# Wider column chunks for the expert MLP: two-piece up-projections, activation and down-projection of the MoE layer

A Trainium2 kernel in Tile, reviewed for correctness before it was run.

## The reference

~~~python
import jax, jax.numpy as jnp
from jax import lax
import numpy as np
D_MODEL = 1024
BATCH = 1
SEQ = 256
DEPTH = 2
HGRN_HEADS = 8
HGRN_EXPAND = 128
HGRN_VDIM = 128
HGRN_KEY_WIDTH = HGRN_HEADS * HGRN_EXPAND
HGRN_VAL_WIDTH = HGRN_HEADS * HGRN_VDIM
HGRN_SCALE = HGRN_EXPAND ** -0.5
CHUNK = 64
F_MIN = 1e-6
CONV_CH = D_MODEL
CONV_K = 3
D_FF = 2816
N_EXPERTS = 8
TOP_K = 2
EPS = 1e-6
N_DENSE = (DEPTH + 1) // 2
N_MOE = DEPTH // 2
IN_SPLITS = (HGRN_KEY_WIDTH, HGRN_KEY_WIDTH, HGRN_VAL_WIDTH, HGRN_VAL_WIDTH,
             CONV_CH, CONV_CH, CONV_CH, D_MODEL, D_MODEL)
IN_WIDTH = sum(IN_SPLITS)
kernel_name = "hgrn2_shortconv_gated_merge_moe"
def rms_norm(x, w):
    xf = x.astype(jnp.float32)
    y = xf * lax.rsqrt(jnp.mean(xf * xf, axis=-1, keepdims=True) + EPS)
    return (y * w.astype(jnp.float32)).astype(x.dtype)
def split_projection(h, w):
    outs = []
    start = 0
    for width in IN_SPLITS:
        outs.append(jnp.einsum('bsd,de->bse', h, w[:, start:start + width]))
        start += width
    return outs
def hgrn2_chunk_recurrence(q, k, v, log_f):
    bsz, seq, nh, kd = q.shape
    vd = v.shape[-1]
    n_chunks = seq // CHUNK
    def to_chunks(t):
        return t.reshape(bsz, n_chunks, CHUNK, nh, t.shape[-1]).transpose(1, 0, 3, 2, 4)
    causal = jnp.tril(jnp.ones((CHUNK, CHUNK), dtype=bool))[:, :, None]
    def step(state, inp):
        qc, kc, vc, gc = inp
        cum = jnp.cumsum(gc, axis=2)
        diff = cum[:, :, :, None, :] - cum[:, :, None, :, :]
        decay = jnp.where(causal, jnp.exp(jnp.where(causal, diff, 0.0)), 0.0)
        scores = jnp.einsum('bhtk,bhtsk,bhsk->bhts', qc, decay, kc)
        o = (jnp.einsum('bhts,bhsv->bhtv', scores, vc)
             + jnp.einsum('bhtk,bhkv->bhtv', qc * jnp.exp(cum), state))
        last = cum[:, :, -1:, :]
        state = (jnp.exp(last[:, :, 0, :])[..., None] * state
                 + jnp.einsum('bhsk,bhsv->bhkv', kc * jnp.exp(last - cum), vc))
        return state, o
    s0 = jnp.zeros((bsz, nh, kd, vd), jnp.float32)
    _, o = lax.scan(step, s0, (to_chunks(q), to_chunks(k), to_chunks(v), to_chunks(log_f)))
    return o.transpose(1, 0, 3, 2, 4).reshape(bsz, seq, nh, vd)
def hybrid_mixer(h, w_in, lb, g_norm_w, conv_w, w_proj_hgrn, w_proj_conv, w_out):
    bsz, seq, _ = h.shape
    q, f_logit, i_in, g_out, b_gate, c_gate, u, gate_a, gate_b = split_projection(h, w_in)
    def heads(t):
        return t.reshape(bsz, seq, HGRN_HEADS, -1).astype(jnp.float32)
    z = heads(f_logit)
    lbh = lb.astype(jnp.float32).reshape(HGRN_HEADS, HGRN_EXPAND)
    f = lbh + (1.0 - lbh) * jax.nn.sigmoid(z)
    log_f = jnp.log(jnp.maximum(f, F_MIN))
    k = (1.0 - lbh) * jax.nn.sigmoid(-z)
    qh = jax.nn.silu(heads(q)) * HGRN_SCALE
    o = hgrn2_chunk_recurrence(qh, k, heads(i_in), log_f)
    o = rms_norm(o, g_norm_w) * jax.nn.silu(heads(g_out))
    y_a = jnp.einsum('bse,ed->bsd', o.reshape(bsz, seq, HGRN_VAL_WIDTH).astype(h.dtype), w_proj_hgrn)
    v = b_gate * u
    vp = jnp.pad(v, ((0, 0), (CONV_K - 1, 0), (0, 0)))
    conv = conv_w[0] * vp[:, 0:seq, :]
    for j in range(1, CONV_K):
        conv = conv + conv_w[j] * vp[:, j:j + seq, :]
    y_b = jnp.einsum('bse,ed->bsd', c_gate * conv, w_proj_conv)
    merged = jax.nn.sigmoid(gate_a) * y_a + jax.nn.sigmoid(gate_b) * y_b
    return jnp.einsum('bsd,de->bse', merged, w_out)
def swiglu(h, w1, w3, w2):
    a = jnp.einsum('bsd,df->bsf', h, w1)
    b = jnp.einsum('bsd,df->bsf', h, w3)
    return jnp.einsum('bsf,fd->bsd', jax.nn.silu(a) * b, w2)
def moe_swiglu(h, router_w, w1, w3, w2):
    bsz, seq, d = h.shape
    t = h.reshape(bsz * seq, d)
    logits = jnp.einsum('td,de->te', t, router_w).astype(jnp.float32)
    top_vals, top_idx = lax.top_k(logits, TOP_K)
    top_w = jax.nn.softmax(top_vals, axis=-1)
    gates = jnp.sum(jax.nn.one_hot(top_idx, N_EXPERTS, dtype=jnp.float32) * top_w[..., None], axis=1)
    gates = gates.astype(h.dtype)
    out = jnp.zeros_like(t)
    for e in range(N_EXPERTS):
        a = t @ w1[e]
        b = t @ w3[e]
        out = out + gates[:, e:e + 1] * ((jax.nn.silu(a) * b) @ w2[e])
    return out.reshape(bsz, seq, d)
def setup_inputs(seed: int = 0) -> dict:
    key = jax.random.key(seed)
    ks = jax.random.split(key, 20)
    nrm = lambda k, shape, fan_in: jax.random.normal(k, shape, jnp.float32) * (fan_in ** -0.5)
    gain = lambda k, shape: 1.0 + 0.05 * jax.random.normal(k, shape, jnp.float32)
    return {
        "x": jax.random.normal(ks[0], (BATCH, SEQ, D_MODEL), jnp.float32),
        "w_in": nrm(ks[1], (DEPTH, D_MODEL, IN_WIDTH), D_MODEL),
        "lower_bounds": 0.1 * jax.random.normal(ks[2], (DEPTH, HGRN_KEY_WIDTH), jnp.float32),
        "hgrn_norm_w": gain(ks[3], (DEPTH, HGRN_VDIM)),
        "conv_w": nrm(ks[4], (DEPTH, CONV_K, CONV_CH), CONV_K),
        "w_proj_hgrn": nrm(ks[5], (DEPTH, HGRN_VAL_WIDTH, D_MODEL), HGRN_VAL_WIDTH),
        "w_proj_conv": nrm(ks[6], (DEPTH, CONV_CH, D_MODEL), CONV_CH),
        "w_out": nrm(ks[7], (DEPTH, D_MODEL, D_MODEL), D_MODEL),
        "norm_mix": gain(ks[8], (DEPTH, D_MODEL)),
        "norm_ffn": gain(ks[9], (DEPTH, D_MODEL)),
        "dense_w1": nrm(ks[10], (N_DENSE, D_MODEL, D_FF), D_MODEL),
        "dense_w3": nrm(ks[11], (N_DENSE, D_MODEL, D_FF), D_MODEL),
        "dense_w2": nrm(ks[12], (N_DENSE, D_FF, D_MODEL), D_FF),
        "router_w": nrm(ks[13], (N_MOE, D_MODEL, N_EXPERTS), D_MODEL),
        "expert_w1": nrm(ks[14], (N_MOE, N_EXPERTS, D_MODEL, D_FF), D_MODEL),
        "expert_w3": nrm(ks[15], (N_MOE, N_EXPERTS, D_MODEL, D_FF), D_MODEL),
        "expert_w2": nrm(ks[16], (N_MOE, N_EXPERTS, D_FF, D_MODEL), D_FF),
        "final_norm": gain(ks[17], (D_MODEL,)),
    }
def reference(x, w_in, lower_bounds, hgrn_norm_w, conv_w, w_proj_hgrn, w_proj_conv, w_out,
              norm_mix, norm_ffn, dense_w1, dense_w3, dense_w2, router_w,
              expert_w1, expert_w3, expert_w2, final_norm):
    lb_soft = jax.nn.softmax(lower_bounds.astype(jnp.float32), axis=0)
    lb_all = jnp.cumsum(lb_soft, axis=0) - lb_soft[0]
    for layer in range(DEPTH):
        h = rms_norm(x, norm_mix[layer])
        x = x + hybrid_mixer(h, w_in[layer], lb_all[layer], hgrn_norm_w[layer], conv_w[layer],
                             w_proj_hgrn[layer], w_proj_conv[layer], w_out[layer])
        h = rms_norm(x, norm_ffn[layer])
        if layer % 2 == 0:
            j = layer // 2
            x = x + swiglu(h, dense_w1[j], dense_w3[j], dense_w2[j])
        else:
            j = layer // 2
            x = x + moe_swiglu(h, router_w[j], expert_w1[j], expert_w3[j], expert_w2[j])
    return rms_norm(x, final_norm)
_drawn_inputs = setup_inputs
def setup_inputs(seed=0):
    import zlib
    import numpy as np
    out = dict(_drawn_inputs(seed))
    spreads = {}
    factors = {'lower_bounds': 4.987}
    for name, (base, spread) in spreads.items():
        noise = np.random.default_rng([zlib.crc32(name.encode()), seed]).standard_normal(out[name].shape)
        drawn = base * np.exp(spread * noise) if base else spread * noise
        out[name] = __import__('jax').numpy.asarray(drawn.astype(out[name].dtype))
    for name, factor in factors.items():
        out[name] = (out[name] * factor).astype(out[name].dtype)
    return out
~~~

## The kernel before

This version passed the check below.

Parts that the change does not touch are left out, as marked.

~~~python
from collections import deque
from contextlib import ExitStack, nullcontext
import concourse.bass as bass
import concourse.tile as tile
from concourse import mybir
from concourse._compat import with_exitstack
from concourse.masks import make_identity
F32 = mybir.dt.float32
F32R = mybir.dt.float32r
I32 = mybir.dt.int32
AF = mybir.ActivationFunctionType
ALU = mybir.AluOpType
AX = mybir.AxisListType
D = 1024
KT = D // 128
S = 256
TT = S // 128
H = 8
NL = 2
FF = 2816
NE = 8
EPS = 1e-6
F_MIN = 1e-6
QSCALE = 128 ** -0.5
FCH = [(c, min(512, FF - c)) for c in range(0, FF, 512)]
@with_exitstack
def trunk_kernel(ctx: ExitStack, tc: tile.TileContext, x, w_in, lower_bounds, hgrn_norm_w, conv_w,
                 w_proj_hgrn, w_proj_conv, w_out, norm_mix, norm_ffn, dense_w1, dense_w3,
                 dense_w2, router_w, expert_w1, expert_w3, expert_w2, final_norm, out):
    nc = tc.nc
    PS = bass.MemoryType.PSUM
    consts = ctx.enter_context(tc.tile_pool(name="consts", bufs=1))
    raws = ctx.enter_context(tc.tile_pool(name="raws", bufs=4))
    his = ctx.enter_context(tc.tile_pool(name="his", bufs=3))
    los = ctx.enter_context(tc.tile_pool(name="los", bufs=2))
    big = ctx.enter_context(tc.tile_pool(name="big", bufs=1))
    small = ctx.enter_context(tc.tile_pool(name="small", bufs=2))
    psum = ctx.enter_context(tc.tile_pool(name="psum", bufs=2, space=PS))
    def bc_row(ap1d, n):
        return bass.AP(tensor=ap1d.tensor, offset=ap1d.offset, ap=[[0, 128], [1, n]])
    def split(src, hi, lo):
        nc.scalar.activation(hi, src, AF.Copy)
        nc.vector.tensor_tensor(lo, src, hi.bitcast(F32), op=ALU.subtract)
    ring = {"raw": deque([None] * 4), "lo": deque([None]), "fine": 0, "order": []}
    def more(*tags):
        ring["raw"].extend(tags)
    def less(*tags):
        for tag in tags:
            if tag in ring["raw"]:
                ring["raw"].remove(tag)
    def from_ring(kind, pool, shape, dt):
        tag = ring[kind][0]
        ring[kind].rotate(-1)
        if tag is None:
            return pool.tile(shape, dt, tag=kind, name="w" + kind)
        return big.tile(shape, dt, tag=tag, name="w" + kind)
    def wload(src2d, k0, nk, c0, ncol):
        ap = src2d[k0 * 128:(k0 + nk) * 128, c0:c0 + ncol].rearrange("(k p) c -> p k c", p=128)
        r = from_ring("raw", raws, [128, nk, ncol], F32)
        nc.sync.dma_start(r, ap)
        hi = his.tile([128, nk, ncol], F32R, tag="hi", name="whi")
        lo = from_ring("lo", los, [128, nk, ncol], F32R)
        order = ring["order"].pop(0) if ring["order"] else (None, None)
        step = 512 if ring["fine"] else nk * ncol
        ring["fine"] = max(ring["fine"] - 1, 0)
        rf, hf, lf = (a.rearrange("p k c -> p (k c)") for a in (r, hi, lo))
        for k in range(0, nk * ncol, step):
# ... lines 68 to 70 left out
            with behind(order[1]):
                nc.vector.tensor_tensor(lf[:, ks], rf[:, ks], hf[:, ks].bitcast(F32), op=ALU.subtract)
        return hi, lo
    def behind(ins):
        return nullcontext() if ins is None else tc.issue_after(ins.ins)
    def ORDER(a, d):
        return [(None, None), (None, None), (None, d), (a, d)]
    beside = []
    def tick():
        while beside:
            try:
                next(beside[0])
                return
            except StopIteration:
                beside.pop(0)
# ... lines 86 to 88 left out
    def mm_cols(src2d, c0, ncol, hh, hl, after={}):
        nct = ncol // 128
        ps = psum.tile([128, nct, S], F32, tag="mm", name="psb")
        nh = (KT * ncol + 2047) // 2048
        per = KT // nh
        for half in range(nh):
            wh, wl = wload(src2d, half * per, per, c0, ncol)
            for k in range(per):
                kt = half * per + k
                for ct in range(nct):
                    cs = slice(ct * 128, ct * 128 + 128)
                    first = kt == 0 and ct % 2 == 0
                    last = kt == KT - 1
                    o = ps[:, ct, :]
                    nc.tensor.matmul(o, wh[:, k, cs], hh[:, kt, :], start=first, stop=False,
                                     skip_group_check=True)
                    nc.tensor.matmul(o, wh[:, k, cs], hl[:, kt, :], start=False, stop=False,
                                     skip_group_check=True)
                    nc.tensor.matmul(o, wl[:, k, cs], hh[:, kt, :], start=False, stop=last,
                                     skip_group_check=True)
                for step in after.get(kt, ()):
                    step()
            tick()
        return ps
    def mm_toks(src2d, c0, hh, hl, after={}):
        ps = psum.tile([128, TT, 512], F32, tag="mm", name="psa")
        for half in range(2):
            wh, wl = wload(src2d, half * 4, 4, c0, 512)
            for k in range(4):
                kt = half * 4 + k
                for t in range(TT):
                    ts = slice(t * 128, t * 128 + 128)
                    o = ps[:, t, :]
                    nc.tensor.matmul(o, hh[:, kt, ts], wh[:, k, :], start=kt == 0, stop=False)
                    nc.tensor.matmul(o, hh[:, kt, ts], wl[:, k, :], start=False, stop=False)
                    nc.tensor.matmul(o, hl[:, kt, ts], wh[:, k, :], start=False, stop=kt == KT - 1)
                for step in after.get(kt, ()):
                    step()
            tick()
        return ps
    xt = consts.tile([128, TT, D], F32, name="xt")
    xsrc = x[0].rearrange("(t p) d -> p t d", p=128)
    prow = [consts.tile([n, 128], F32, name="prow") for n in (16, 80)]
    MIX, FFN_, CONV, LB, PEND = 0, 16, 32, 80, 96
# ... lines 133 to 138 left out
    ident = consts.tile([128, 128], F32, name="ident")
    make_identity(nc, ident)
    mhalf = consts.tile([128, 2 * H], F32, name="mhalf")
    nc.vector.memset(mhalf, -0.5)
    msq = consts.tile([128, 2, TT], F32, name="msq")
    rstd = consts.tile([128, TT], F32, name="rstd")
    def square(t, dh, tag="st11"):
        cs = slice(dh * 512, dh * 512 + 512)
        nc.scalar.activation(big.tile([128, 512], F32, tag=tag, name="junk"), xt[:, t, cs], AF.Square, scale=1.0 / 32,
                             accum_out=msq[:, dh, t:t + 1])
    def make_rstd(ts=slice(0, TT)):
        r = rstd[:, ts]
        nc.vector.scalar_tensor_tensor(r, msq[:, 0, ts], EPS, msq[:, 1, ts], op0=ALU.add, op1=ALU.add)
        nc.gpsimd.tensor_tensor(r, r, mhalf[:, ts], op=ALU.pow)
    def big8(tag, shape, dt=F32):
        return big.tile(shape, dt, tag=tag, name=tag)
    pcol = consts.tile([128, PEND], F32, name="pcol")
    def params(i, c0, n):
        pcp = psum.tile([128, 512], F32, tag="mm", name="pcp")
        nc.tensor.transpose(pcp[:, 0:n], prow[i], ident[0:n, 0:n])
        nc.vector.tensor_copy(pcol[:, c0:c0 + n], pcp[:, 0:n])
    params(0, MIX, 16)
    def to_cols(src, tags):
        hh, hl = (big8(tag, [128, KT, S], F32R) for tag in tags)
        for j in range(KT // 2):
            ps = transposed(src, j)
            split(ps, hh[:, 2 * j:2 * j + 2, :], hl[:, 2 * j:2 * j + 2, :])
        return hh, hl
    def transposed(src, j):
        ps = psum.tile([128, 2, S], F32, tag="so"[j % 2], name="pst")
        for i in range(2):
            kt = 2 * j + i
            for t in range(TT):
                nc.tensor.transpose(ps[:, i, t * 128:t * 128 + 128], src[:, t, kt * 128:kt * 128 + 128], ident)
        return ps
    def scaled_split(src, wcol, hi, lo):
        nc.scalar.activation(hi, src, AF.Copy, scale=wcol)
        return nc.vector.scalar_tensor_tensor(lo, src, wcol, hi.bitcast(F32), op0=ALU.mult, op1=ALU.subtract)
    cur = {}
    def cols(w, half):
        if half == 0:
            cur["x"] = [big8(tag, [128, KT, S], F32R) for tag in ("hlA", "hlB")]
        hh, hl = cur["x"]
        for j in range(half * 2, half * 2 + 2):
            ps = transposed(xt, j)
            for i in range(2):
                kt = 2 * j + i
                scaled_split(ps[:, i, :], pcol[:, w + kt:w + kt + 1], hh[:, kt, :], hl[:, kt, :])
    rbc = consts.tile([128, S], F32, name="rbc")
    def make_rbc():
        make_rstd()
        dg = big.tile([128, S], F32, tag="st00", name="dg")
        for t in range(TT):
            nc.vector.tensor_scalar(dg[:, t * 128:t * 128 + 128], ident, rstd[:, t:t + 1], None, op0=ALU.mult)
        ps = psum.tile([128, S], F32, tag="o", name="prb")
        nc.tensor.matmul(ps, ones, dg, start=True, stop=True)
        nc.vector.tensor_copy(rbc, ps)
    def by_rbc(out, src):
        n = src.shape[1]
        return nc.vector.tensor_tensor(out, src, rbc[:, None, :].to_broadcast([128, n, S]), op=ALU.mult)
    ones = consts.tile([128, 128], F32, name="ones")
    nc.gpsimd.memset(ones, 1.0)
    cols(MIX, 0)
    cols(MIX, 1)
    lb = consts.tile([128, NL, H], F32, name="lb")
    om = consts.tile([128, NL, H], F32, name="om")
    def bounds():
        l0, l1 = pcol[:, LB:LB + 8], pcol[:, LB + 8:PEND]
        sm = consts.tile([128, 6, H], F32, name="sm")
# ... lines 208 to 220 left out
    lt = consts.tile([128, NE, NE], F32, name="lt")
    nc.gpsimd.memset(lt, 1.0)
    nc.gpsimd.affine_select(out=lt, in_=lt, pattern=[[1, NE], [-1, NE]], compare_op=ALU.is_ge,
                            fill=0.0, base=-1, channel_multiplier=0)
    up = consts.tile([128, 128], F32, name="up")
    nc.gpsimd.memset(up, 1.0)
    nc.gpsimd.affine_select(out=up, in_=up, pattern=[[1, 128]], compare_op=ALU.is_ge, fill=0.0,
                            base=-1, channel_multiplier=-1)
    iota = consts.tile([128, 128], F32, name="iota")
    nc.gpsimd.iota(iota, pattern=[[1, 128]], base=0, channel_multiplier=0,
                   allow_small_or_imprecise_dtypes=True)
    wbf = consts.tile([128, D], F32, name="wbf")
    nc.gpsimd.dma_start(wbf, bc_row(final_norm, D))
    bmask = consts.tile([128, 32, 4], F32, name="bmask")
    nc.gpsimd.memset(bmask, 1.0)
    nc.gpsimd.affine_select(out=bmask, in_=bmask, pattern=[[-4, 32], [0, 4]], compare_op=ALU.is_ge,
                            fill=0.0, base=0, channel_multiplier=1)
    nc.gpsimd.affine_select(out=bmask, in_=bmask, pattern=[[4, 32], [1, 4]], compare_op=ALU.is_ge,
                            fill=0.0, base=0, channel_multiplier=-1)
    levels = [4, 8, 16, 32, 64]
    masks = {}
    for m in levels[:3]:
        mk = consts.tile([128, 64 // m, m], F32, name=f"mask{m}")
        nc.gpsimd.memset(mk, 1.0)
        nc.gpsimd.affine_select(out=mk, in_=mk, pattern=[[-2 * m, 64 // m], [0, m]],
                                compare_op=ALU.is_ge, fill=0.0, base=0, channel_multiplier=1)
        nc.gpsimd.affine_select(out=mk, in_=mk, pattern=[[2 * m, 64 // m], [0, m]],
                                compare_op=ALU.is_ge, fill=0.0, base=m - 1, channel_multiplier=-1)
        masks[m] = mk
    def scores(fc, kk, qq, st):
        mul = lambda o, a, b: nc.vector.tensor_tensor(o, a, b, op=ALU.mult)
        rc = big8("bu", [128, 2, 1024])
        for g in range(2):
# ... lines 254 to 267 left out
            for t in range(TT):
                ts = slice(t * 128, t * 128 + 128)
                ps = psum.tile([128, 4, 128], F32, tag="s", name="psd")
# ... lines 271 to 281 left out
            for m in levels:
                nb = 64 // m
                for t in range(TT):
                    ps = psum.tile([128, 4, nb, m], F32, tag="s", name="psl")
# ... lines 286 to 310 left out
            ps = psum.tile([128, 4, 128], F32, tag="s", name="psx")
# ... lines 312 to 316 left out
    def readout(st, v, gw, on):
        oss = small.tile([128, TT * H], F32, tag="oss", name="oss")
        orr = small.tile([128, TT * H], F32, tag="orr", name="orr")
        for t in range(TT):
            for g in range(2):
                ps = psum.tile([128, 4, 128], F32, tag="o", name="pso")
# ... lines 323 to 346 left out
    def route_start(l):
        rw = consts.tile([128, KT, NE], F32, name="rw")
# ... lines 349 to 356 left out
        moe_ps["pl"] = psum.tile([128, TT, NE], F32, tag="o", name="pl")
        for name in ("lg", "rank", "sel", "posm"):
            moe_ps[name] = consts.tile([128, TT, NE], F32, name=name)
        moe_ps["pp"] = psum.tile([128, 3, NE], F32, tag="o", name="pp")
    def route_cols(t, half):
        hc = big.tile([128, 4, 128], F32, tag=("st02", "st12")[t], name="hc")
        moe_ps["hc", t, half] = hc
        ps = psum.tile([128, 4, 128], F32, tag="s", name="pst")
# ... lines 365 to 367 left out
        return nc.scalar.activation(hc, ps, AF.Copy)
    def route_logits(t, half):
        for kt in range(half * 4, half * 4 + 4):
            nc.tensor.matmul(moe_ps["pl"][:, t, :], moe_ps["hc", t, half][:, kt % 4, :], moe_ps["rw"][:, kt, :],
                             start=kt == 0 and t == 0, stop=kt == KT - 1, skip_group_check=True)
    def route_rows(t, half):
        xw, hh, hl = (moe_ps[n] for n in ("xw", "hh", "hl"))
        cs = slice(half * 512, half * 512 + 512)
        nc.vector.tensor_tensor(xw[:, t, cs], xt[:, t, cs], moe_ps["wb"][:, cs], op=ALU.mult)
        nc.scalar.activation(hh[:, t, cs], xw[:, t, cs], AF.Copy)
    def route_low(t, half):
        xw, hh, hl = (moe_ps[n] for n in ("xw", "hh", "hl"))
        cs = slice(half * 512, half * 512 + 512)
# ... lines 381 to 399 left out
    def mixer(l):
        wi = w_in[l]
        hh, hl = cur["x"]
        ring["fine"] = 4
        def first():
            for t in range(TT):
                for dh in range(2):
# ... lines 407 to 432 left out
        st = [[big.tile([128, 4, 128], F32, tag=f"st{g}{p}", name="st") for p in range(3)]
# ... lines 434 to 444 left out
        hw = small.tile([128, 128], F32, tag="hw", name="hw", bufs=1)
# ... lines 446 to 512 left out
        for g in range(2):
            def done(t, src):
                cs = slice(g * 512, g * 512 + 512)
                nc.vector.tensor_tensor(xt[:, t, cs], xt[:, t, cs], src, op=ALU.add)
# ... lines 517 to 532 left out
            psg = [psum.tile([128, 512], F32, tag="mm", name="psa") for _ in range(TT)]
            parts = [wload(w_out[l], 0, 4, 512, 512)]
            parts.append(wload(w_out[l], 4, 4, 512, 512))
            for t in range(TT):
                for kt in range(KT):
                    wh, wl = (a[:, kt % 4, :] for a in parts[kt // 4])
                    ts = slice(t * 128, t * 128 + 128)
                    o = psg[t]
                    nc.tensor.matmul(o, mh[:, kt, ts], wh, start=kt == 0, stop=False)
                    nc.tensor.matmul(o, mh[:, kt, ts], wl, start=False, stop=False)
                    nc.tensor.matmul(o, ml[:, kt, ts], wh, start=False, stop=kt == KT - 1)
                    for step, *args in PLAN.get(t * KT + kt, ()):
                        step(*args)
                done(t, psg[t])
# ... lines 547 to 552 left out
    PLAN = {5: [(route_cols, 0, 0)], 6: [(route_cols, 1, 0)], 8: [(route_logits, 0, 0), (route_rows, 0, 0), (route_low, 0, 0)],
            9: [(route_logits, 1, 0), (route_rows, 1, 0), (route_low, 1, 0)], 11: [(route_cols, 0, 1)],
            13: [(route_logits, 0, 1), (route_rank, 0), (route_rows, 0, 1), (route_low, 0, 1)]}
    def dense(l):
# ... lines 557 to 559 left out
        j = l // 2
        pend = None
        ys = []
        def load(c0, n, d0, dn):
            return wload(dense_w2[j], c0 // 128, n // 128, d0, dn)
        def down(c0, n, ah, al, w, dh, cs):
            nt = n // 128
            for k in range(nt):
                for t in range(TT):
                    ts = slice(t * 128, t * 128 + 128)
                    o, wh, wl = ys[t * 2 + dh], w[0][:, k, cs], w[1][:, k, cs]
                    last = c0 + n == FF and k == nt - 1
                    nc.tensor.matmul(o, ah[:, k, ts], wh, start=c0 == 0 and k == 0, stop=False)
                    nc.tensor.matmul(o, ah[:, k, ts], wl, start=False, stop=False)
                    nc.tensor.matmul(o, al[:, k, ts], wh, start=False, stop=last)
        lo_, hi_ = slice(0, 512), slice(512, 1024)
        for ci, (c0, n) in enumerate(FCH):
            nt = n // 128
            pa = mm_cols(dense_w1[j], c0, n, hh, hl, enter if ci == 0 else {})
            sa = big8(("fc", "kk")[ci % 2], [128, nt, S])
            by_rbc(sa, pa)
            nc.scalar.activation(sa, sa, AF.Silu)
            pb = mm_cols(dense_w3[j], c0, n, hh, hl)
            nc.vector.tensor_tensor(sa, sa, pb, op=ALU.mult)
            ah = big8(("qq", "v")[ci % 2], [128, nt, S], F32R)
            al = big8(("bu", "sg7")[ci % 2], [128, nt, S], F32R)
            split(sa, ah, al)
            if ci == 0:
                ys = [psum.tile([128, 512], F32, tag="o" if i < 2 else "s", name="y") for i in range(4)]
            elif c0 + n < FF:
                for dh in range(2):
                    down(*pend, load(*pend[:2], dh * 512, 512), dh, lo_)
            else:
                def add(dh):
                    cs = (lo_, hi_)[dh]
                    for t in range(TT):
                        nc.vector.scalar_tensor_tensor(xt[:, t, cs], ys[t * 2 + dh], rstd[:, t:t + 1], xt[:, t, cs],
                                                       op0=ALU.mult, op1=ALU.add)
                    for t in range(TT):
                        square(t, dh)
                w0 = load(*pend[:2], 0, 512)
                w = load(c0, n, 0, 1024)
                down(*pend, w0, 0, lo_)
                down(c0, n, ah, al, w, 0, lo_)
                add(0)
                ring["lo"] = deque(["tokB"])
                w1 = load(*pend[:2], 512, 512)
                ring["lo"] = deque([None])
                down(*pend, w1, 1, lo_)
                cols(MIX + 8 * (l + 1), 0)
                down(c0, n, ah, al, w, 1, hi_)
                add(1)
            pend = (c0, n, ah, al)
    def finish():
        fin = big8("bu", [128, TT, D])
# ... lines 615 to 617 left out
        for t in range(TT):
            for dh in range(2):
                cs = slice(dh * 512, dh * 512 + 512)
                nc.vector.scalar_tensor_tensor(fin[:, t, cs], xt[:, t, cs], rstd[:, t:t + 1], wbf[:, cs],
                                               op0=ALU.mult, op1=ALU.mult)
                nc.sync.dma_start(osrc[:, t, cs], fin[:, t, cs])
    def moe(l):
# ... lines 625 to 630 left out
        s1 = consts.tile([128, TT, NE], F32, name="sel1")
        s2 = consts.tile([128, TT, NE], F32, name="sel2")
        rg = consts.tile([128, TT, NE, 2], F32, name="rg")
        sc = consts.tile([128, NE, 2], F32, name="sc")
        nc.vector.tensor_copy(rg[:, :, :, 0], rstd[:, :, None].to_broadcast([128, TT, NE]))
        cnt = consts.tile([128, 1], F32, name="cnt")
        cnti = consts.tile([128, 1], I32, name="cnti")
        tmp = consts.tile([128, TT, NE], F32, name="rtmp")
        top = consts.tile([128, 2, TT], F32, name="top")
        mx2 = consts.tile([128, TT], F32, name="mx2")
        gates = rg[:, :, :, 1]
        def make_gates():
            nc.vector.tensor_tensor(lg, lg, rstd[:, :, None].to_broadcast([128, TT, NE]), op=ALU.mult)
            for i, s in enumerate((s1, s2)):
                nc.vector.tensor_tensor(tmp, lg, s, op=ALU.mult)
                nc.vector.tensor_reduce(top[:, i, :], tmp, axis=AX.X, op=ALU.add)
# ... lines 647 to 654 left out
            for t in range(TT):
                nc.vector.tensor_scalar(gates[:, t, :], s1[:, t, :], top[:, 0, t:t + 1], None, op0=ALU.mult)
                nc.vector.scalar_tensor_tensor(gates[:, t, :], s2[:, t, :], top[:, 1, t:t + 1], gates[:, t, :],
                                               op0=ALU.mult, op1=ALU.add)
        def late():
            nc.vector.tensor_scalar(s1, rank, 0.0, None, op0=ALU.is_equal)
            nc.vector.tensor_scalar(s2, rank, 1.0, None, op0=ALU.is_equal)
            make_gates()
            for t in range(TT):
                nc.tensor.matmul(pp[:, 2, :], ones, sel[:, t, :], start=False, stop=t == 1, skip_group_check=True)
            nc.vector.tensor_reduce(cnt, pp[:, 2, :], axis=AX.X, op=ALU.max)
            nc.vector.tensor_copy(cnti, cnt)
        def slots(base):
            P2 = big8("sg7", [128, TT, NE, 128], F32R)
            P = [P2[:, t] for t in range(TT)]
            def hot(e2, ts=range(TT)):
                for t in ts:
                    for e in (2 * e2, 2 * e2 + 1):
                        d = nc.vector.tensor_scalar(P[t][:, e, :], iota, float(base + 1), posm[:, t, e:e + 1],
                                                    op0=ALU.add, op1=ALU.is_equal)
                return d
            def hot_t():
                PT = big8("v", [128, NE, S], F32R)
                for e2 in range(NE // 2):
                    ps = psum.tile([128, 2, S], F32, tag="s", name="ppt")
                    for i in range(2):
                        for t in range(TT):
                            nc.tensor.transpose(ps[:, i, t * 128:t * 128 + 128],
                                                P[t][:, 2 * e2 + i, :].bitcast(F32), ident)
                    nc.scalar.activation(PT[:, 2 * e2:2 * e2 + 2, :], ps, AF.Copy)
                if base == 0:
                    by_slot(0, slice(1, 2))
                return PT
            def gather(e2, first=False):
                xh = big8(("bu", "fc")[e2 % 2], [128, KT, 256], F32R)
                xl = big8(("kk", "qq")[e2 % 2], [128, KT, 256], F32R)
                def prod(pg, jj, part, t):
                    for i in range(2):
                        dsl = slice((2 * jj + i) * 128, (2 * jj + i) * 128 + 128)
                        last["prod"] = nc.tensor.matmul(pg[:, i, :], part[:, t, dsl], P[t][:, 2 * e2:2 * e2 + 2, :],
                                                        start=t == 0 and i == 0, stop=t == 1,
                                                        skip_group_check=True)
                def take(pg, jj, part):
                    js = slice(2 * jj, 2 * jj + 2)
                    if part is hh:
                        nc.scalar.activation(xh[:, js, :], pg, AF.Copy)
                    elif jj == 1:
                        nc.scalar.activation(xl[:, js, :], pg, AF.Copy)
                    else:
                        last["gather"] = nc.vector.tensor_copy(xl[:, js, :], pg)
                if first:
                    hot(e2, [0])
                    pgs = {}
                    for jj in range(KT // 2):
                        if jj < 2:
                            both = psum.tile([128, 2, 2, 256], F32, tag="mm", name="pg")
                        for pi, part in enumerate((hh, hl)):
                            if jj < 2:
                                pgs[jj, pi] = both[:, pi]
                            elif jj == 2:
                                pgs[jj, pi] = psum.tile([128, 2, 256], F32, tag="s", name="pg")
                            if jj < 3:
                                prod(pgs[jj, pi], jj, part, 0)
                    route_slots(1)
                    last["hot"] = hot(e2, [1])
                    for jj in range(KT // 2):
                        for pi, part in enumerate((hh, hl)):
                            if jj == 3:
                                pgs[jj, pi] = psum.tile([128, 2, 256], F32, tag="os"[pi], name="pg")
                                prod(pgs[jj, pi], jj, part, 0)
                            prod(pgs[jj, pi], jj, part, 1)
                            take(pgs[jj, pi], jj, part)
                else:
                    for jj in range(KT // 2):
                        for part in (hh, hl):
                            pg = psum.tile([128, 2, 256], F32, tag="s", name="pg")
                            for t in range(TT):
                                prod(pg, jj, part, t)
                            take(pg, jj, part)
                by_slot(e2, slice(0, 1 if first else 2))
                return xh, xl
            def by_slot(e2, which):
                pr = psum.tile([128, 2, 2], F32, tag="s", name="pr")
                for i in range(2):
                    for t in range(TT):
                        nc.tensor.matmul(pr[:, i, which], P[t][:, 2 * e2 + i, :].bitcast(F32),
                                         rg[:, t, 2 * e2 + i, which], start=t == 0 and i == 0, stop=t == 1,
                                         skip_group_check=True)
                nc.vector.tensor_copy(sc[:, 2 * e2:2 * e2 + 2, which], pr[:, :, which])
            def up_proj(src, c0, n, o, xh, xl, es):
                nh = (KT * n + 2047) // 2048
                per = KT // nh
                for half in range(nh):
                    wh, wl = wload(src, half * per, per, c0, n)
                    for k in range(per):
                        kt = half * per + k
                        nc.tensor.matmul(o, xh[:, kt, es], wh[:, k, :], start=kt == 0, stop=False)
                        nc.tensor.matmul(o, xh[:, kt, es], wl[:, k, :], start=False, stop=False)
                        nc.tensor.matmul(o, xl[:, kt, es], wh[:, k, :], start=False, stop=kt == KT - 1)
            def turn(e, c0, n, ci, sa, ys):
                nt = n // 128
                ps = psum.tile([128, nt, 128], F32, tag="s", name="pta")
                for k in range(nt):
                    nc.tensor.transpose(ps[:, k, :], sa[:, k * 128:k * 128 + 128], ident)
                ah = big.tile([128, nt, 128], F32R, tag=f"st{ci % 2}1", name="ahe")
                al = big.tile([128, nt, 128], F32R, tag=f"st{ci % 2}2", name="ale")
                split(ps, ah, al)
                return e, c0, n, ah, al, ys
            def down(e, c0, n, ah, al, ys, PT, halves=(0, 1)):
                nt = n // 128
                for d0, dn in ([(h * 512, 512) for h in halves] if n == 512 else [(0, 1024)]):
                    wh, wl = wload(expert_w2[j, e], c0 // 128, nt, d0, dn)
                    for dh in range(dn // 512):
                        for k in range(nt):
                            o = ys[d0 // 512 + dh]
                            ds_ = slice(dh * 512, dh * 512 + 512)
                            first = c0 == 0 and k == 0
                            end = c0 + n == FF and k == nt - 1
                            nc.tensor.matmul(o, ah[:, k, :], wh[:, k, ds_], start=first, stop=False)
                            nc.tensor.matmul(o, ah[:, k, :], wl[:, k, ds_], start=False, stop=False)
                            nc.tensor.matmul(o, al[:, k, :], wh[:, k, ds_], start=False, stop=end)
                if c0 + n == FF:
                    if e % 2 == 0:
                        last["y"] = big8("tokA", [128, 2, D], F32R)
                        for dh in range(2):
                            cs = slice(dh * 512, dh * 512 + 512)
                            gated(ys[dh], e, [last["y"][:, q, cs] for q in range(2)])
                        return
                    for dh in range(2):
                        cs = slice(dh * 512, dh * 512 + 512)
                        odd = [big.tile([128, 512], F32R, tag=tag, name="y")
                               for tag in (("st01", "st02"), ("st00", "st10"))[dh]]
                        gated(ys[dh], e, odd)
                        for t in range(TT):
                            ps = psum.tile([128, 512], F32, tag="mm" if e == NE - 1 and dh == 1 else "s", name="psc")
                            for i, y in enumerate(([last["y"][:, q, cs] for q in range(2)], odd)):
                                for q in range(2):
                                    nc.tensor.matmul(ps, PT[:, e - 1 + i, t * 128:t * 128 + 128], y[q],
                                                     start=i == q == 0, stop=i == q == 1)
                            nc.vector.tensor_tensor(xt[:, t, cs], xt[:, t, cs], ps, op=ALU.add)
                            if e == NE - 1:
                                square(t, dh, "kk")
            def gated(src, e, y):
                g = sc[:, e, 1:2]
                nc.scalar.activation(y[0], src, AF.Copy, scale=g)
                nc.vector.scalar_tensor_tensor(y[1], src, g, y[0].bitcast(F32), op0=ALU.mult, op1=ALU.subtract)
            pend = None
            PT = None
            if base > 0:
                hot(0)
            nxt = gather(0, base == 0)
            if base == 0:
                c, d = last["cols"], last["hot"]
                ring["order"] = [(None, None), (None, d), (c, d), (c, d)]
            d_gather, p_gather = last["gather"], last["prod"]
            for e in range(NE):
                if e % 2 == 0:
                    xh, xl = nxt
                es = slice((e % 2) * 128, (e % 2) * 128 + 128)
                ys = [psum.tile([128, 512], F32, tag="o", name="ye") for _ in range(2)]
                for ci, (c0, n) in enumerate(FCH):
                    final = e == NE - 1 and c0 + n == FF
                    if final:
                        ring["fine"] = 5
                    ab = psum.tile([128, 2, 512], F32, tag="mm", name="ab")
                    up_proj(expert_w1[j, e], c0, n, ab[:, 0, 0:n], xh, xl, es)
                    if e == 0 and ci == 0:
                        with behind(d_gather), behind(p_gather):
                            for e2 in range(1, NE // 2):
                                hot(e2)
                            if base == 0:
                                late()
                    if base == 0 and e == 0 and ci == 4:
                        less("tokA")
                    if e == 0 and ci == 3:
                        less("v")
                        PT = hot_t()
                    if pend is not None:
                        pend = turn(*pend)
                    up_proj(expert_w3[j, e], c0, n, ab[:, 1, 0:n], xh, xl, es)
                    if e % 2 == 1 and e + 1 < NE and ci == 2:
                        less("fc", "qq")
                        nxt = gather(e // 2 + 1)
                    if pend is not None and not final:
                        down(*pend, PT)
                    sa = big.tile([128, n], F32, tag=f"st{ci % 2}0", name="sae")
                    nc.scalar.activation(sa, ab[:, 0, 0:n], AF.Silu, scale=sc[:, e, 0:1])
                    nc.vector.scalar_tensor_tensor(sa, ab[:, 1, 0:n], sc[:, e, 0:1], sa, op0=ALU.mult, op1=ALU.mult)
                    if final:
                        down(*pend, PT, [0])
                        end = turn(e, c0, n, ci, sa, ys)
                        down(*pend, PT, [1])
                        down(*end, PT)
                    pend = (e, c0, n, ci, sa, ys)
        slots(0)
        finish()
        n_max = nc.values_load(cnti[0:1, 0:1], min_val=0, max_val=S)
        with tc.If(n_max > 128):
            slots(128)
            finish()
    for l in range(NL):
        mixer(l)
        if l % 2 == 0:
            dense(l)
        else:
            moe(l)
_INS = ['x', 'w_in', 'lower_bounds', 'hgrn_norm_w', 'conv_w', 'w_proj_hgrn', 'w_proj_conv', 'w_out',
        'norm_mix', 'norm_ffn', 'dense_w1', 'dense_w3', 'dense_w2', 'router_w', 'expert_w1',
        'expert_w3', 'expert_w2', 'final_norm']
_OUTS = [((1, 256, 1024), 'float32')]
def kernel(**inputs):
    import numpy as _np
    import concourse.bacc as _bacc
    import concourse.tile as _tile
    from concourse import mybir as _mybir
    from concourse.bass_utils import run_bass_kernel_spmd as _run
    nc = _bacc.Bacc("TRN2", target_bir_lowering=False, num_devices=1)
    arrays, args = {}, []
    for name in _INS:
        a = _np.ascontiguousarray(inputs[name])
        arrays[f"in_{name}_dram"] = a
        args.append(nc.dram_tensor(f"in_{name}_dram", a.shape, _mybir.dt.from_np(a.dtype), kind="ExternalInput").ap())
    for i, (shape, dtype) in enumerate(_OUTS):
        dt = _mybir.dt.from_np(_np.dtype(dtype))
        args.append(nc.dram_tensor(f"out_{i}_dram", shape, dt, kind="ExternalOutput").ap())
# ... lines 880 to 882 left out
    got = tuple(r.results[0][f"out_{i}_dram"] for i in range(len(_OUTS)))
    return got[0]
~~~

## The change

The expert MLP walks its 2816 hidden columns in chunks of 1024 instead of 512, so each weight load covers two contraction tiles with long contiguous rows. The w1 and w3 products now each get a two-bank PSUM tile, and each chunk is activated, transposed and split in two pieces of at most 512 columns. Down-projection loads take two row tiles across all 1024 output columns. Activation runs before the previous chunk's down-projection, so the PSUM tiles are freed early for the next chunk.

~~~diff
--- before.py
+++ after.py
@@ -22,8 +22,9 @@
 EPS = 1e-6
 F_MIN = 1e-6
 QSCALE = 128 ** -0.5
 FCH = [(c, min(512, FF - c)) for c in range(0, FF, 512)]
+WIDE = [(c, min(1024, FF - c)) for c in range(0, FF, 1024)]
 @with_exitstack
 def trunk_kernel(ctx: ExitStack, tc: tile.TileContext, x, w_in, lower_bounds, hgrn_norm_w, conv_w,
                  w_proj_hgrn, w_proj_conv, w_out, norm_mix, norm_ffn, dense_w1, dense_w3,
                  dense_w2, router_w, expert_w1, expert_w3, expert_w2, final_norm, out):
@@ -741,39 +742,45 @@
                                          rg[:, t, 2 * e2 + i, which], start=t == 0 and i == 0, stop=t == 1,
                                          skip_group_check=True)
                 nc.vector.tensor_copy(sc[:, 2 * e2:2 * e2 + 2, which], pr[:, :, which])
             def up_proj(src, c0, n, o, xh, xl, es):
-                nh = (KT * n + 2047) // 2048
-                per = KT // nh
-                for half in range(nh):
-                    wh, wl = wload(src, half * per, per, c0, n)
-                    for k in range(per):
-                        kt = half * per + k
-                        nc.tensor.matmul(o, xh[:, kt, es], wh[:, k, :], start=kt == 0, stop=False)
-                        nc.tensor.matmul(o, xh[:, kt, es], wl[:, k, :], start=False, stop=False)
-                        nc.tensor.matmul(o, xl[:, kt, es], wh[:, k, :], start=False, stop=kt == KT - 1)
-            def turn(e, c0, n, ci, sa, ys):
+                for part in range(KT // 2):
+                    wh, wl = wload(src, part * 2, 2, c0, n)
+                    for k in range(2):
+                        kt = part * 2 + k
+                        for p in range(0, n, 512):
+                            ps_ = slice(p, min(p + 512, n))
+                            op = o[:, p // 512, 0:ps_.stop - p]
+                            nc.tensor.matmul(op, xh[:, kt, es], wh[:, k, ps_], start=kt == 0, stop=False)
+                            nc.tensor.matmul(op, xh[:, kt, es], wl[:, k, ps_], start=False, stop=False)
+                            nc.tensor.matmul(op, xl[:, kt, es], wh[:, k, ps_], start=False, stop=kt == KT - 1)
+            def activate(e, c0, n, p, pa, pb):
+                m = min(512, n - p * 512)
+                sa = big.tile([128, m], F32, tag=f"st{p}0", name="sae")
+                nc.scalar.activation(sa, pa[:, p, 0:m], AF.Silu, scale=sc[:, e, 0:1])
+                nc.vector.scalar_tensor_tensor(sa, pb[:, p, 0:m], sc[:, e, 0:1], sa, op0=ALU.mult, op1=ALU.mult)
+                return e, c0 + p * 512, m, p, sa
+            def turn(e, c0, n, p, sa, ys):
                 nt = n // 128
                 ps = psum.tile([128, nt, 128], F32, tag="s", name="pta")
                 for k in range(nt):
                     nc.tensor.transpose(ps[:, k, :], sa[:, k * 128:k * 128 + 128], ident)
-                ah = big.tile([128, nt, 128], F32R, tag=f"st{ci % 2}1", name="ahe")
-                al = big.tile([128, nt, 128], F32R, tag=f"st{ci % 2}2", name="ale")
+                ah = big.tile([128, nt, 128], F32R, tag=f"st{p}1", name="ahe")
+                al = big.tile([128, nt, 128], F32R, tag=f"st{p}2", name="ale")
                 split(ps, ah, al)
                 return e, c0, n, ah, al, ys
-            def down(e, c0, n, ah, al, ys, PT, halves=(0, 1)):
-                nt = n // 128
-                for d0, dn in ([(h * 512, 512) for h in halves] if n == 512 else [(0, 1024)]):
-                    wh, wl = wload(expert_w2[j, e], c0 // 128, nt, d0, dn)
-                    for dh in range(dn // 512):
-                        for k in range(nt):
-                            o = ys[d0 // 512 + dh]
+            def down(e, c0, n, ah, al, ys, PT):
+                for k0 in range(0, n // 128, 2):
+                    wh, wl = wload(expert_w2[j, e], c0 // 128 + k0, 2, 0, 1024)
+                    for k in range(2):
+                        for dh in range(2):
+                            o = ys[dh]
                             ds_ = slice(dh * 512, dh * 512 + 512)
-                            first = c0 == 0 and k == 0
-                            end = c0 + n == FF and k == nt - 1
-                            nc.tensor.matmul(o, ah[:, k, :], wh[:, k, ds_], start=first, stop=False)
-                            nc.tensor.matmul(o, ah[:, k, :], wl[:, k, ds_], start=False, stop=False)
-                            nc.tensor.matmul(o, al[:, k, :], wh[:, k, ds_], start=False, stop=end)
+                            first = c0 == 0 and k0 + k == 0
+                            end = c0 + n == FF and k0 + k == n // 128 - 1
+                            nc.tensor.matmul(o, ah[:, k0 + k, :], wh[:, k, ds_], start=first, stop=False)
+                            nc.tensor.matmul(o, ah[:, k0 + k, :], wl[:, k, ds_], start=False, stop=False)
+                            nc.tensor.matmul(o, al[:, k0 + k, :], wh[:, k, ds_], start=False, stop=end)
                 if c0 + n == FF:
                     if e % 2 == 0:
                         last["y"] = big8("tokA", [128, 2, D], F32R)
                         for dh in range(2):
@@ -797,9 +804,9 @@
             def gated(src, e, y):
                 g = sc[:, e, 1:2]
                 nc.scalar.activation(y[0], src, AF.Copy, scale=g)
                 nc.vector.scalar_tensor_tensor(y[1], src, g, y[0].bitcast(F32), op0=ALU.mult, op1=ALU.subtract)
-            pend = None
+            pend = []
             PT = None
             if base > 0:
                 hot(0)
             nxt = gather(0, base == 0)
@@ -811,42 +818,40 @@
                 if e % 2 == 0:
                     xh, xl = nxt
                 es = slice((e % 2) * 128, (e % 2) * 128 + 128)
                 ys = [psum.tile([128, 512], F32, tag="o", name="ye") for _ in range(2)]
-                for ci, (c0, n) in enumerate(FCH):
+                for ci, (c0, n) in enumerate(WIDE):
                     final = e == NE - 1 and c0 + n == FF
                     if final:
                         ring["fine"] = 5
-                    ab = psum.tile([128, 2, 512], F32, tag="mm", name="ab")
-                    up_proj(expert_w1[j, e], c0, n, ab[:, 0, 0:n], xh, xl, es)
+                    pa = psum.tile([128, 2, 512], F32, tag="mm", name="ab")
+                    up_proj(expert_w1[j, e], c0, n, pa, xh, xl, es)
                     if e == 0 and ci == 0:
                         with behind(d_gather), behind(p_gather):
                             for e2 in range(1, NE // 2):
                                 hot(e2)
                             if base == 0:
                                 late()
-                    if base == 0 and e == 0 and ci == 4:
+                    if base == 0 and e == 0 and ci == 2:
                         less("tokA")
-                    if e == 0 and ci == 3:
+                    if e == 0 and ci == 1:
                         less("v")
                         PT = hot_t()
-                    if pend is not None:
-                        pend = turn(*pend)
-                    up_proj(expert_w3[j, e], c0, n, ab[:, 1, 0:n], xh, xl, es)
-                    if e % 2 == 1 and e + 1 < NE and ci == 2:
+                    pend = [turn(*x) for x in pend]
+                    pb = psum.tile([128, 2, 512], F32, tag="mm", name="ab")
+                    up_proj(expert_w3[j, e], c0, n, pb, xh, xl, es)
+                    if e % 2 == 1 and e + 1 < NE and ci == 1:
                         less("fc", "qq")
                         nxt = gather(e // 2 + 1)
-                    if pend is not None and not final:
-                        down(*pend, PT)
-                    sa = big.tile([128, n], F32, tag=f"st{ci % 2}0", name="sae")
-                    nc.scalar.activation(sa, ab[:, 0, 0:n], AF.Silu, scale=sc[:, e, 0:1])
-                    nc.vector.scalar_tensor_tensor(sa, ab[:, 1, 0:n], sc[:, e, 0:1], sa, op0=ALU.mult, op1=ALU.mult)
+                    here = [activate(e, c0, n, p, pa, pb) + (ys,) for p in range((n + 511) // 512)]
+                    for i, x in enumerate(pend):
+                        down(*x, PT)
+                        if final:
+                            here[i] = turn(*here[i])
                     if final:
-                        down(*pend, PT, [0])
-                        end = turn(e, c0, n, ci, sa, ys)
-                        down(*pend, PT, [1])
-                        down(*end, PT)
-                    pend = (e, c0, n, ci, sa, ys)
+                        for x in here:
+                            down(*x, PT)
+                    pend = here
         slots(0)
         finish()
         n_max = nc.values_load(cnti[0:1, 0:1], min_val=0, max_val=S)
         with tc.If(n_max > 128):
~~~

## The check

The check is the build for the chip, then a run in the instruction-level simulator with its race detector on. The run must end, and the outputs must be finite and agree with the reference within bounds. The ways it can end:

A. it passes
B. a data race: two accesses to the same memory (SBUF, PSUM or DRAM) that nothing orders, a PSUM bank conflict among them
C. a semaphore race: a wait that different increments can meet, or an increment or clear that is not ordered with a wait and can change what the wait sees
D. deadlock or hang: instructions wait on each other for ever, whether the build finds the cycle, the simulator stops, or the run times out
E. NaN or inf turns up in an output or on the way
F. wrong values: finite, but they differ from the reference by more than the check allows
G. a read of memory that was never written or still holds another tile's data, or an access out of bounds
H. the build refuses the kernel: no space, an operand or instruction that the hardware rules do not allow, or a check of the builder such as low-precision accumulation
I. the chip stops the program with an error

## The review, before the run

**Shapes and indices.** `WIDE` is (0,1024), (1024,1024), (2048,768).
- `up_proj` makes four loads of `[128, 2, n]`, at most 2048 floats, the same maximum as before.
- Pieces are 512+512 or 512+256. Each lands in its own bank `o[:, p // 512, ...]`, so each `start=kt == 0` clears only its own bank.
- `down` steps by two row tiles over 4 or 2, so all 22 row tiles are covered. `first` and `end` each hit once per output bank.
- `activate(...) + (ys,)` matches the signature of `turn`. Safe.

**PSUM budget.** "mm" is 2 slots of 2 banks, "o" is 2 banks and "s" is 2 banks, eight in total. `pa` and `pb` fill both "mm" slots. `activate` frees both, and it waits only for the old `sa`, which `turn` has already read in the same trip. Safe in itself.

**Weight ring.** The four `ring["order"]` entries now all go to w1 loads, and they name earlier instructions. `less("tokA")`, `less("v")` and the `gather` of the next pair still come before the tags are needed. Safe.

**Numerics.** The three-product split and the scales are unchanged. Only the order of loads differs.

**The st tags (bufs=1) around the end of an odd expert.** This is the place that deserves the least trust.

`sa` now takes `st{p}0`, so each trip's two pieces hold both st00 and st10 until the next trip's `turn` transposes them. Meanwhile the last `down` of an odd expert still allocates its scatter operands as `(("st01", "st02"), ("st00", "st10"))[dh]`.

Before the change, `down(*pend, PT)` stood ahead of the new `sa`, so st00 and st10 were idle there. Now `here = [activate(...)...]` stands ahead of `down(*x, PT)`.

Take e=2, ci=0, where `pend` holds the last two pieces of e=1:

1. `activate` writes `sa` for expert 2 into st00 and st10. Their readers are the transposes in `turn` at e=2, ci=1.
2. `down` of expert 1's last piece reaches `c0 + n == FF`. For dh=0, `odd` uses st01/st02. The first piece's `down` has finished with these, so this half passes.
3. For dh=1, `gated` must write st00 and st10. Tiles of one tag are first written in code order, so it waits until expert 2's `sa` is released, which means after the ci=1 transposes.
4. Those transposes write `pta`, tag "s". Earlier in code order on "s" are the two `psc` tiles of dh=1; the "mm" alternative applies only when `e == NE - 1`.
5. The first matmuls of those `psc` tiles read `last["y"]` in tokA, which is ready, so both "s" slots are taken. Their remaining matmuls need `odd` in st00/st10, and the slots free only after the add into `xt`.

The cycle is: `odd` (st00/st10) waits for expert 2's `sa`, which waits for the transposes into `pta`, which wait for an "s" slot, which waits for `psc`, which waits for `odd`. Reordering other ready work cannot help, because "s" has exactly two slots and both are held. The same shape recurs at e=4 and e=6.

**Final expert.** Here `turn` for each piece comes before the closing `down`, so st00/st10 are already read. st01/st02 are free after the first piece's `down`. This path is safe, but the scheduler would not get that far.

**Races.** All storage goes through tracked tiles, so a slot conflict shows as a wait and not as an unordered access. Every read element is written: n=768 reads only `0:m` of each bank.

Chances: A 6%, B 1%, C 1%, D 87%, E 0.5%, F 1.5%, G 1%, H 1.5%, I 0.5%.

Forecast: D.

## The result

The version deadlocked.

~~~text
DeadlockException: Deadlock detected!
Tile y_9545 (needed by I-9547, InstActivation from kernel.py::806) is waiting for a slot of tag 'st00' of pool 'big' (bufs=1); all of that tag's slots are held by sae_9469.
Tile pta_9634 (needed by I-9635, InstMatmult from kernel.py::766) is waiting for a slot of tag 's' of pool 'psum' (bufs=2); all of that tag's slots are held by psc_9549, psc_9555.
Tile whi_9787 (needed by I-9789, InstActivation from kernel.py::71) is waiting for a slot of tag 'hi' of pool 'his' (bufs=3); all of that tag's slots are held by whi_9733, whi_9751, whi_9769.
Tile wraw_9931 (needed by I-9932, InstDMACopy from kernel.py::61) is waiting for a slot of tag 'hlD' of pool 'big' (bufs=1); all of that tag's slots are held by wraw_9785.
Tile wraw_9949 (needed by I-9950, InstDMACopy from kernel.py::61) is waiting for a slot of tag 'raw' of pool 'raws' (bufs=4); all of that tag's slots are held by wraw_9804, wraw_9822, wraw_9840, wraw_9895.
Tile wraw_10009 (needed by I-10010, InstDMACopy from kernel.py::61) is waiting for a slot of tag 'sg8' of pool 'big' (bufs=1); all of that tag's slots are held by wraw_9858.
Tile wraw_10048 (needed by I-10049, InstDMACopy from kernel.py::61) is waiting for a slot of tag 'hlC' of pool 'big' (bufs=1); all of that tag's slots are held by wraw_9913.
If the tiles on a line above must be live at the same time, raise bufs= for their tag or give some of them another tag.
  line 885, in kernel: with _tile.TileContext(nc) as tc:
~~~

## The repair

A later version passed the same check. Against the failing version:

~~~diff
--- before.py
+++ after.py
@@ -836,27 +836,31 @@
                     if e == 0 and ci == 1:
                         less("v")
                         PT = hot_t()
                     pend = [turn(*x) for x in pend]
                     pb = psum.tile([128, 2, 512], F32, tag="mm", name="ab")
                     up_proj(expert_w3[j, e], c0, n, pb, xh, xl, es)
                     if e % 2 == 1 and e + 1 < NE and ci == 1:
                         less("fc", "qq")
                         nxt = gather(e // 2 + 1)
-                    here = [activate(e, c0, n, p, pa, pb) + (ys,) for p in range((n + 511) // 512)]
+                    def acts():
+                        return [activate(e, c0, n, p, pa, pb) + (ys,) for p in range((n + 511) // 512)]
+                    if not final:
+                        for x in pend:
+                            down(*x, PT)
+                        pend = acts()
+                        continue
+                    here = acts()
                     for i, x in enumerate(pend):
                         down(*x, PT)
-                        if final:
-                            here[i] = turn(*here[i])
-                    if final:
-                        for x in here:
-                            down(*x, PT)
-                    pend = here
+                        here[i] = turn(*here[i])
+                    for x in here:
+                        down(*x, PT)
         slots(0)
         finish()
         n_max = nc.values_load(cnti[0:1, 0:1], min_val=0, max_val=S)
         with tc.If(n_max > 128):
             slots(128)
             finish()
     for l in range(NL):
         mixer(l)
         if l % 2 == 0:
~~~

## Why

The fault is the place of `here = [activate(e, c0, n, p, pa, pb) + (ys,) for p in range((n + 511) // 512)]`. It stands ahead of `down(*x, PT)` for the pieces left in `pend`. Two uses of the tags st00 and st10 then cross. `activate` writes its pieces into `tag=f"st{p}0"`. The closing `down` of an odd expert takes `(("st01", "st02"), ("st00", "st10"))[dh]` for its gated outputs.

Take the first chunk of the even expert that follows an odd one, for example e=2, ci=0. `pend` then holds the odd expert's last two pieces, of 512 and 256 columns. Code order from there, with the numbers counted out (one counter runs over tiles and instructions, and a load with its twelve matmuls takes 18):

1. `activate` allocates `sae_9469` on st00 and the second piece, 9472, on st10.
2. Three down loads follow, 9475 to 9528. The dh=0 half of the scatter, on st01 and st02, ends at 9544.
3. The dh=1 half allocates `y_9545` on st00. I-9547 is its first write, the activation in `gated` (line 806). Its scatter tiles are `psc_9549` and `psc_9555`, tag "s".
4. The next trip, ci=1, allocates `pa` (9561) and makes four w1 loads, 9562 to 9633.
5. `turn` then allocates `pta_9634`, tag "s". Its transposes (line 766) are the last readers of `sae_9469`.

The holder `sae_9469` precedes the waiter `y_9545`, and the holder's last reader comes after the waiter. That alone need not deadlock, since other ready work may be reordered. The two `psc` tiles close the cycle. Their first matmuls read `last["y"]`, which is ready, so both take their "s" slots. Their later matmuls read `odd`, which is not written.

So `y_9545` waits for `sae_9469`. That tile waits for the transposes into `pta_9634`, which wait for an "s" slot held by `psc_9549` and `psc_9555`. Those two wait for `y_9545`.

The other five lines are a backlog. Counting on, the down loads of ci=1 start at 9731. `whi_9733`, `whi_9751` and `whi_9769` belong to its first three loads, whose matmuls need the `ah` and `al` that `turn` never makes. `whi_9787` is the fourth load. The `wraw` lines are loads of ci=2 and of the next expert.

The version before the change was free of this, because `down(*pend, PT)` preceded the new `sa` in every trip but the final one, whose `pend` stops short of `FF`. An odd expert's scatter operands came before the next expert's `sa` on those tags.

The repair restores that order for every trip but the last one: `if not final:`, then `for x in pend: down(*x, PT)`, then `pend = acts()` and `continue`. The odd expert's `y` tiles now precede the next expert's `sa` on st00 and st10, and by then `turn` has read the old `sa`. This removes the cycle itself and does not merely quiet the builder.

The final trip keeps its old order. It is safe because its `pend` ends at column 2048, short of `FF`, and both new pieces are turned before the closing `down`. Wrapping the activation in `def acts():` only lets it be called in two places. `WIDE`, the two-piece `up_proj` and the two-row `down` loads are unchanged by the repair and were not the cause.

The counts fit e=2, 4 or 6 alike. No tool line says which; e=2 is the first in code order. Moving `odd` to tags of its own, or giving `psc` other slots, might also serve; not run. The cost of holding both "mm" slots through `down` is not shown.

## On a chip

No program for the chip came out: the exception was raised at `with _tile.TileContext(nc) as tc:`, while the kernel was being built. The cycle runs over real storage, so waits emitted for the same order could never be met, and the Trainium skill's page "Debugging Trainium Hangs" lists an unsatisfiable set of dependencies among the causes of a hang. That hang itself is an inference; not run.

## The review in hindsight

The review was right in letter and in mechanism. The deciding step was to follow one tag over an expert boundary: "Before the change, `down(*pend, PT)` stood ahead of the new `sa`, so st00 and st10 were idle there."

It then looked for a reason why the wait could never end, and found that the first `psc` matmuls read `last["y"]`, so both "s" slots are taken before `odd` exists. The tool's first two lines name exactly these holders and waiters. The view that the final trip was safe also agrees with the repair, which keeps that trip's order and passed.

One remark reaches less far than it sounds: `activate` "waits only for the old `sa`". That holds at ci=0. At ci=1 the new `sa` also queues behind `y_9545` on st00. The review marked the remark "in itself" and took up the tags afterwards, so nothing was lost.

## What to carry to other kernels

When a change moves a producer ahead of older pending work, list every tag the producer writes and look for the same tags in that work, helper functions and rare branches such as the last chunk included. If the older work comes later in code order on a one-slot tag, it waits for the producer's last reader, so find where that reader stands. Then check whether the reader needs a slot, here one of two PSUM slots, that half-finished tiles of the older work already hold.
